# A change to a kernel

A Trainium2 kernel in raw Bass. Each change is traced through the code before it is run; then its result is given, and at the end why.

## The inputs

From the reference program:

~~~python
D_MODEL = 2048
BATCH = 1
SEQ = 256
DEPTH = 1
HEAD_DIM = 128
ATTN_Q_HEADS = 8
ATTN_KV_HEADS = 2
ATTN_GROUP = ATTN_Q_HEADS // ATTN_KV_HEADS
WINDOW = 128
ATTN_BLOCK = 128
ROPE_THETA = 10000.0
RET_HEADS = 8
RET_QK_DIM = 128
RET_V_DIM = 256
RET_CHUNK = 128
PEER_HEADS = 8
PEER_N_KEYS = 128
PEER_N_EXPERTS = PEER_N_KEYS * PEER_N_KEYS
PEER_TOPK = 16
PEER_KEY_DIM = 256
PEER_HALF_DIM = PEER_KEY_DIM // 2
PEER_TOKEN_BLOCK = 128
NORM_EPS = 1e-6
ATTN_Q_W = ATTN_Q_HEADS * HEAD_DIM
ATTN_KV_W = ATTN_KV_HEADS * HEAD_DIM
RET_QK_W = RET_HEADS * RET_QK_DIM
RET_V_W = RET_HEADS * RET_V_DIM
IN_WIDTHS = (ATTN_Q_W, ATTN_KV_W, ATTN_KV_W, RET_QK_W, RET_QK_W, RET_V_W, RET_V_W, D_MODEL, D_MODEL)
IN_WIDTH = ATTN_Q_W + 2 * ATTN_KV_W + 2 * RET_QK_W + 2 * RET_V_W + 2 * D_MODEL
D_MIX = D_MODEL
ATT_HEADS = (D_MIX // 2) // HEAD_DIM
D_ATT = ATT_HEADS * HEAD_DIM
D_RNN = D_MIX - D_ATT
RNN_BLOCKS = 8
RNN_BLOCK = D_RNN // RNN_BLOCKS
CONV_WIDTH = 4
LRU_C = 8.0
def setup_inputs(seed=0):
    out = dict(first_inputs(seed))
    for name, value in second_inputs(seed + 1).items():
        if name != "x":
            out[name + "_2"] = value
    return out
def setup_inputs(seed=0):
    import zlib
    import numpy as np
    out = dict(_drawn_inputs(seed))
    spreads = {}
    factors = {'attn_sinks': 3.276,
     'mix_norm_2': 3.021,
     'b_forget_2': 3.424,
     'q_norm_2': 8.0,
     'k_norm_2': 4.865,
     'b_rec_gate_2': 21.521,
     'b_in_gate_2': 8.0,
     'ple_norm_2': 64.0,
     'ffn_norm_2': 6.499}
    for name, (base, spread) in spreads.items():
        noise = np.random.default_rng([zlib.crc32(name.encode()), seed]).standard_normal(out[name].shape)
        drawn = base * np.exp(spread * noise) if base else spread * noise
        out[name] = __import__('jax').numpy.asarray(drawn.astype(out[name].dtype))
    for name, factor in factors.items():
        out[name] = (out[name] * factor).astype(out[name].dtype)
    return out
~~~

## The kernel

This version passes the check below. Parts that the changes do not touch are left out, as marked.

~~~python
import concourse.bass as bass
from concourse import mybir
from contextlib import ExitStack
P = 128
D = 2048
T2 = 2
KC = D // P
CH = 512
SLOTS = 4
UNIT = 4096
HEADS = 8
HD = 128
EXPERTS = 32
DE = 256
CAP = 64
PAIRS = EXPERTS // 2
MAX_ROUNDS = 2 * P // CAP
TOPK = 16
RING = 6
BATCH = 2 * TOPK
PICKS = T2 * P
EPS = 1e-6
NEG = -1e30
LOWEST = -3e38
QA, KA, VA, QR, KR, VR, GR, P1W = 0, 1024, 1280, 1536, 2560, 3584, 5632, 7680
GATE_A, GATE_R = P1W, P1W + D
Q2, K2, V2, RN2, P2W = 0, 1024, 2048, 3072, 4096
W2_F, W2_RX, W2_RG = 3072, 3080, 4104
UA, UB, UC, UD, UE, UF, UG = 0, 30, 58, 66, 74, 94, 102
QCA, QCB, QCC, QCD, QCE, QCF, QCH = 0, 15, 23, 27, 31, 41, 45
CREDITS = 4
CONST_AT = {}
CONST_W = 0
PACKED = 512
# ... lines 35 to 39 left out
CHUNK_E = [("rx", 0), ("rx", 1), ("q", 0), ("q", 1), ("k", 0), ("k", 1), ("v", 0), ("v", 1),
           ("rg", 0), ("rg", 1)]
def steps_of_first_block():
    after = {6: [("tr", QA, QA, 512)], 7: [("tr", QA + 512, QA + 512, 512)], 8: [("tr", KA, KA, 256)],
             9: [("S", 0)], 10: [("T", 0), ("V", 0), ("S", 1)], 11: [("T", 1), ("V", 1), ("S", 2)],
             12: [("T", 2), ("V", 2), ("S", 3)], 13: [("T", 3), ("V", 3)],
             15: [("tr", QR, QR, 512)], 16: [("tr", QR + 512, QR + 512, 512)],
             17: [("tr", KR, KR, 512)], 18: [("tr", KR + 512, KR + 512, 512)],
             3: [("rope", 0)], 5: [("rope", 1)], 14: [("rope", 2), ("rope", 3)],
# ... lines 49 to 60 left out
def steps_of_second_block():
    return {1: [("FL", 0)], 3: [("conv", 0)], 4: [("LG", 0)], 5: [("LG", 1), ("lru", 0)],
            6: [("FC", 0)], 7: [("qknorm", 0)], 9: [("tr", Q2, Q2, 512)],
            10: [("tr", Q2 + 512, Q2 + 512, 512)],
            11: [("qknorm", 1)], 13: [("tr", K2, K2, 512)], 14: [("tr", K2 + 512, K2 + 512, 512)],
            15: [("S", 4)], 16: [("T", 4), ("V", 4), ("S", 5)], 17: [("T", 5), ("V", 5), ("S", 6)],
            18: [("T", 6), ("V", 6), ("S", 7)], 19: [("T", 7), ("V", 7), ("gelu", 0)]}
def two_blocks(nc, A, consts, out):
    f32, u32 = mybir.dt.float32, mybir.dt.uint32
    ALU, ACT, AX = mybir.AluOpType, mybir.ActivationFunctionType, mybir.AxisListType.X
    AFTER1, AFTER2 = steps_of_first_block(), steps_of_second_block()
    ds = bass.ds
    ctx = ExitStack()
    with ctx:
        def sb(name, shape, dt=f32):
            return ctx.enter_context(nc.sbuf_tensor(name, shape, dt))
        def sem(name):
            return ctx.enter_context(nc.semaphore(name))
        H = sb("H", [P, T2, D])
        XT = sb("XT", [P, T2, D])
        XS = sb("XS", [P, T2, D])
        W = sb("W", [P, SLOTS, UNIT])
        big = sb("big", [P, 19456])
        C = sb("C", [P, CONST_W])
        gains_raw = big[:, 0:256].rearrange("p (a n) -> p a n", a=2)
        GT = sb("GT", [P, 144])
        WR = sb("WR", [P, KC, 36])
        WF = sb("WF", [P, KC, 8])
# ... lines 89 to 92 left out
        def const(name):
            return C[:, CONST_AT[name][0]:CONST_AT[name][1]]
# ... lines 95 to 104 left out
        KDEC = big[:, 15360:16384].rearrange("p (h d) -> p h d", h=8)
        IN = big[:, 18432:18944].rearrange("p (b t c) -> p b t c", b=2, t=2)
        KV = big[:, 18944:19456].rearrange("p (b e) -> p b e", b=2)
        QT = big[:, 0:4096].rearrange("p (t n) -> p t n", t=2)
        KT = big[:, 4096:6144].rearrange("p (b n) -> p b n", b=16)
        KEYS = big[:, 6144:8192].rearrange("p (b d) -> p b d", b=16)
        S = big[:, 8192:12288].rearrange("p (t b n) -> p t b n", t=2, b=16)
        HN = big[:, 12288:16384].rearrange("p (t n) -> p t n", t=2)
        GROW = big[:, 16384:18432]
        CAND = big[:, 0:2048].rearrange("p (h c) -> p h c", h=8)
        HOT = big[:, 2048:4096].rearrange("p (h b i) -> p h b i", h=8, b=16)
        PU = big[:, 4096:4608].bitcast(u32).rearrange("p (a h b) -> p a h b", a=4, h=8)
        TV = big[:, 6144:6656].rearrange("p (t h q k) -> p t h q k", t=2, h=8, q=2)
        TIU = big[:, 6656:7168].bitcast(u32).rearrange("p (t h q k) -> p t h q k", t=2, h=8, q=2)
        TIF = big[:, 7168:7680].rearrange("p (t h q k) -> p t h q k", t=2, h=8, q=2)
        BV = big[:, 7680:7936].rearrange("p (t h k) -> p t h k", t=2, h=8)
        DIAG = big[:, 18944:19456].rearrange("p (b s) -> p b s", b=4)
        PF = big[:, 18432:18944].rearrange("p (a h b) -> p a h b", a=4, h=8)
        P2 = big[:, 0:2 * P2W].rearrange("p (t n) -> p t n", t=2)
        RXP = 260
        RX = big[:, 8192:8192 + 8 * RXP].rearrange("p (b s) -> p b s", b=8)
        DECAY_A = RX[:, :, 0:256]
        WREC = big[:, 10272:11296].rearrange("p (b j) -> p b j", b=8)
        WING = big[:, 11296:12320].rearrange("p (b j) -> p b j", b=8)
        TMP = big[:, 10272:12320].rearrange("p (b s) -> p b s", b=8)
        RGATE = big[:, 12320:14368].rearrange("p (b s) -> p b s", b=8)
        IGATE = big[:, 14368:16416].rearrange("p (b s) -> p b s", b=8)
        XC = XSf[:, 0:2048].rearrange("p (b s) -> p b s", b=8)
        GELU = XSf[:, 2048:4096].rearrange("p (b s) -> p b s", b=8)
        PX = P2[:, :, RN2:P2W]
        CT = small[:, 384:640]
        SM = big[:, 16416:17440].rearrange("p (h k) -> p h k", h=4)
        PT = big[:, 17440:18464].rearrange("p (t c) -> p t c", t=2)
        PT1 = big[:, 17408:18432].rearrange("p (t c) -> p t c", t=2)
        SM1 = big[:, 16384:17408].rearrange("p (h k) -> p h k", h=4)
        XTE = XS[:, :, :].rearrange("p b (k s) -> p b k s", k=KC)
        PACK_W = PACKED + CAP
        XPA = XT[:, :, :].rearrange("p t n -> p (t n)")[:, 0:7 * PACK_W].rearrange("p (k s) -> p k s", k=7)
        XPB = big[:, 0:9 * PACK_W].rearrange("p (k s) -> p k s", k=9)
        PIN = big[:, 5184:5696].rearrange("p (t n) -> p t n", t=2)
        PINT = big[:, 5696:6208].rearrange("p (t n) -> p t n", t=2)
        HID = big[:, 6208:6464]
        SIL = big[:, 6464:6720]
        HS = big[:, 6720:7744].rearrange("p (b n) -> p b n", b=2)
        HIDT = HS[:, :, 0:256].rearrange("p b (f s) -> p b f s", f=2)
        SELT = HS[:, :, 256:512]
        SELW = big[:, 7744:8256].rearrange("p (b t s) -> p b t s", b=2, t=2)
        YS = big[:, 8256:10304]
        SELP = big[:, 8256:9280].rearrange("p (t s) -> p t s", t=2)
        iota512 = big[:, 9280:9792]
        PICK = big[:, 10304:10368].rearrange("p (t e) -> p t e", t=2)
        RANK = big[:, 10368:10436].rearrange("p (t e) -> p t e", t=2)
        CW = big[:, 10436:10504].rearrange("p (t e) -> p t e", t=2)
        COMB = CW[:, :, 0:EXPERTS]
        now_rank = big[:, 10504:10512].rearrange("p (t e) -> p t e", t=2)
        now_cw = big[:, 10512:10520].rearrange("p (t e) -> p t e", t=2)
        most, over = big[:, 10520:10521], big[:, 10521:10524]
        rounds = big[:, 10524:10525].bitcast(mybir.dt.int32)
        BEGIN = big[:, 10528:10560]
        begin = big[:, 10560:10592].bitcast(mybir.dt.int32)
        COUNT = big[:, 10592:10624]
        ONE = big[:, 10624:10752].rearrange("p (q t e) -> p q t e", q=2, t=2)
        AT = big[:, 10752:10816].rearrange("p (t e) -> p t e", t=2)
        ONE_AT = big[:, 10816:10944].rearrange("p (q t e) -> p q t e", q=2, t=2)
        PLACE = big[:, 10944:10948].rearrange("p (q t) -> p q t", q=2)
        WD = big[:, 11264:19456].rearrange("p (e f n) -> p e f n", e=2, f=2)
        WUP = big[:, 11264:15360].rearrange("p (k n) -> p k n", k=2)
        ss, rms, rstd = small[:, 0:2], small[:, 2:4], small[:, 4:6]
        mx, nmx, rs, es, rden = (small[:, 8 + 4 * j:12 + 4 * j] for j in range(5))
        STATS = small[:, 32:128].rearrange("p (g s) -> p g s", g=16)
        MV = small[:, 128:160].rearrange("p (g s) -> p g s", g=16)
        ORMS, ORSTD = small[:, 160:176], small[:, 176:192]
        hrms = small[:, 192:208].rearrange("p (t h) -> p t h", t=2)
        hrstd = small[:, 208:224].rearrange("p (t h) -> p t h", t=2)
        SPV = small[:, 224:248]
        SPZ, SPS, SPQ, SPA = (small[:, 248 + 24 * j:272 + 24 * j] for j in range(4))
        CUM = small[:, 344:360].rearrange("p (t h) -> p t h", t=2)
        LF = small[:, 360:376].rearrange("p (t h) -> p t h", t=2)
        lru_neg, lru_pos = small[:, 376:384], small[:, 0:8]
        gate_sum = small[:, 96:112].rearrange("p (t h) -> p t h", t=2)
        dots = small[:, 32:64]
        acts = small[:, 64:80]
        wts = small[:, 80:96]
        RL = small[:, 32:112].rearrange("p (t e) -> p t e", t=2)
        ML = small[:, 112:176].rearrange("p (t e) -> p t e", t=2)
        TOPV = small[:, 176:208].rearrange("p (t g e) -> p t g e", t=2, g=2)
        TOPU = small[:, 208:240].bitcast(u32).rearrange("p (t g e) -> p t g e", t=2, g=2)
        TOPF = small[:, 240:272].rearrange("p (t g e) -> p t g e", t=2, g=2)
        GEXP = small[:, 272:280].rearrange("p (t g) -> p t g", t=2)
        RSC = small[:, 280:296].rearrange("p (t g) -> p t g", t=2)
        HOT32 = small[:, 448:512].rearrange("p (t e) -> p t e", t=2)
        bank = [ctx.enter_context(nc.psum_tensor(f"bank{i}", [P, CH], f32)) for i in range(8)]
# ... lines 197 to 230 left out
        hsq_ready, hrms_ready, qk_ready = sem("hsq_ready"), sem("hrms_ready"), sem("qk_ready")
        routed, route_in, route_exp, comb_ready = (
            sem(n) for n in ("routed", "route_in", "route_exp", "comb_ready"))
        ranked, rounds_ready, sel_ready, iota_loaded = (
            sem(n) for n in ("ranked", "rounds_ready", "sel_ready", "iota_loaded"))
        places_ready, packed_mm, packed_act, packed_dve, begin_ready, windows, window_ready = (
            sem(n) for n in ("places_ready", "packed_mm", "packed_act", "packed_dve", "begin_ready", "windows",
                             "window_ready"))
        silu_ready, hid_ready, selt_mm, selt_kept, y_mm, y_act, y_dve = (
            sem(n) for n in ("silu_ready", "hid_ready", "selt_mm", "selt_kept", "y_mm", "y_act", "y_dve"))
        gu_loaded = [sem(f"gu_loaded{s}") for s in range(SLOTS)]
        dn_loaded = [sem(f"dn_loaded{e}") for e in range(2)]
        gu_used, dn_used = sem("gu_used"), sem("dn_used")
        scat_mm, scat_added, moe_done = (sem(n) for n in ("scat_mm", "scat_added", "moe_done"))
        ple_loaded, up_done, out_ready, out_stored = (
            sem(n) for n in ("ple_loaded", "up_done", "out_ready", "out_stored"))
        block = ctx.enter_context(nc.Block())
        def unit_count(u):
            return 16 * (u // SLOTS + 1)
        def slot(u, n):
            return W[:, u % SLOTS, :].rearrange("p (k n) -> p k n", n=n)
        def half_slot(half, e):
            return (2 * half + e + 2) % SLOTS
        def half_of(half, e):
            return W[:, half_slot(half, e), :].rearrange("p (g n) -> p g n", g=2)
        def packed(k):
            return XPA[:, k, 0:PACKED] if k < 7 else XPB[:, k - 7, 0:PACKED]
        def moving(half, e, k):
            return half_of(half, e)[:, :, k * DE:(k + 1) * DE]
        def down_row(n):
            b = n % RING
            return W[:, (2 + b // 2) % SLOTS, (b % 2) * D:(b % 2 + 1) * D]
        def up_row(n):
            b = n % RING
            return W[:, 1, b * D:(b + 1) * D] if b < 2 else (XT if b < 4 else XS)[:, b % 2, :]
        def group(n):
            return 4 * ((n // 2) % 2), n % 2, P * (n % 2 + 1)
        def att(n):
            return (P1, QA, KA, VA, SM1, PT1) if n < 4 else (P2, Q2, K2, V2, SM, PT)
        @block.sync
        def _(sp):
            def load(u, src, i=None, per=0, n=CH):
                if u >= SLOTS:
                    sp.wait_ge(w_used, i * per + (u - SLOTS + 1) if i is not None else u - SLOTS + 1)
                sp.dma_start(slot(u, n), src).then_inc(w_loaded[u % SLOTS], 16)
            def rows(w, k0, k, c, n=CH):
                return w.rearrange("(k p) n -> p k n", p=P)[:, k0:k0 + k, ds(c, n)]
            w_in, w_ab, w_rb, w_out = A["w_in"][0], A["w_attn_branch"][0], A["w_ret_branch"][0], A["w_out"][0]
            sp.dma_start(H[:, :, :], A["x"][0].rearrange("(t p) n -> p t n", p=P)).then_inc(x_loaded, 16)
# ... lines 280 to 297 left out
            def load_square(u0, w):
                with sp.Fori(0, 2) as i:
                    for j in range(4):
                        load(u0 + j, rows(w, 8 * (j % 2), 8, i * (2 * CH) + (j // 2) * CH), i, 4)
# ... lines 302 to 317 left out
            wg = A["w_expert_gate_2"].rearrange("o e (p k) n -> p (o e) (k n)", p=P)
            wu = A["w_expert_up_2"].rearrange("o e (p k) n -> p (o e) (k n)", p=P)
            wd = A["w_expert_down_2"].rearrange("o e (k p) n -> p (o e k) n", p=P)
            def load_half(half, e, expert):
                to = half_of(half, e)
                loaded = gu_loaded[half_slot(half, e)]
                run = slice(half * D, (half + 1) * D)
                sp.dma_start(to[:, 0:1, :], wg[:, expert, run]).then_inc(loaded, 16)
                sp.dma_start(to[:, 1:2, :], wu[:, expert, run]).then_inc(loaded, 16)
            def load_down(e, chunks):
                sp.dma_start(WD[:, e, :, :], wd[:, chunks, :]).then_inc(dn_loaded[e], 16)
            sp.wait_ge(attn_kept, 8)
            sp.wait_ge(rnn_ready, 1)
            sp.dma_start(iota512, consts[:, CONST_W:CONST_W + PACKED]).then_inc(iota_loaded, 16)
            for half in range(2):
                for e in range(2):
                    sp.wait_ge(w_used, UG - 3 + 2 * half + e)
                    load_half(half, e, slice(e, e + 1))
            sp.dma_start(PIN, A["p_2"][0, 0].rearrange("(t p) n -> p t n", p=P)).then_inc(ple_loaded, 16)
            sp.wait_ge(rounds_ready, 1)
            n_rounds = sp.value_load(rounds[0:1, 0:1], min_val=1, max_val=MAX_ROUNDS)
            sp.sem_inc(gu_used, 4)
            sp.sem_inc(dn_used, 1)
            with sp.Fori(0, n_rounds) as r:
                with sp.Fori(0, PAIRS // 2 - 1) as i:
                    for p in range(2):
                        sp.wait_ge(dn_used, r * PAIRS + i * 2 + (p + 1))
                        for e in range(2):
                            load_down(e, ds(i * 8 + (2 * p + e) * 2, 2))
                        for half in range(2):
                            sp.wait_ge(gu_used, r * (2 * PAIRS) + i * 4 + (2 * p + half + 5))
                            for e in range(2):
                                load_half(half, e, ds(i * 4 + (2 * p + 2 + e), 1))
                for pair in (PAIRS - 2, PAIRS - 1):
                    sp.wait_ge(dn_used, r * PAIRS + (pair + 1))
                    for e in range(2):
                        load_down(e, slice(4 * pair + 2 * e, 4 * pair + 2 * e + 2))
                    for half in range(2):
                        sp.wait_ge(gu_used, r * (2 * PAIRS) + (2 * pair + half + 5))
                        for e in range(2):
                            nxt = 2 * ((pair + 1) % PAIRS) + e
                            load_half(half, e, slice(nxt, nxt + 1))
            sp.wait_ge(dn_used, n_rounds * PAIRS + 1)
            sp.dma_start(WUP, A["w_ple_up_2"][0].rearrange("(k p) n -> p k n", p=P)).then_inc(ple_loaded, 16)
            w_pg = A["w_ple_gate_2"][0]
            for j in range(8):
                if j < SLOTS:
                    sp.wait_ge(gu_loaded[(UG + j) % SLOTS], n_rounds * (32 * PAIRS) + 32)
                load(UG + j, rows(w_pg, 8 * (j % 2), 8, CH * (j // 2)))
            out_t = out[0].rearrange("(t p) n -> p t n", p=P)
            for n in range(4):
                sp.wait_ge(out_ready, n + 1)
                sp.dma_start(out_t[:, :, CH * n:CH * (n + 1)], H[:, :, CH * n:CH * (n + 1)]).then_inc(out_stored, 16)
            sp.wait_ge(out_stored, 64)
        @block.gpsimd
        def _(pool):
            r = 0
            for name in ("attn_norm", "ffn_norm", "mix_norm_2", "ffn_norm_2", "ple_norm_2"):
                pool.dma_start(gains_raw[r:r + 16, 0, :], A[name].rearrange("o (k p) -> (o k) p", p=P)).then_inc(g_loaded, 16)
                r += 16
            pool.dma_start(gains_raw[0:32, 1, :], A["conv_w_2"].rearrange("o c (k p) -> (o c k) p", p=P)).then_inc(g_loaded, 16)
            r = 32
            for name in ("conv_b_2", "b_rec_gate_2", "b_in_gate_2", "lru_lambda_2"):
                pool.dma_start(gains_raw[r:r + 8, 1, :], A[name].rearrange("o (k p) -> (o k) p", p=P)).then_inc(g_loaded, 16)
                r += 8
            pool.dma_start(rowc[:, 0:8], A["attn_sinks"].to_broadcast([P, 8])).then_inc(rows_loaded, 16)
            pool.dma_start(rowc[:, 8:16], A["b_forget_2"].to_broadcast([P, 8])).then_inc(rows_loaded, 16)
            pool.dma_start(rowc[:, 16:144], A["q_norm_2"].to_broadcast([P, P])).then_inc(rows_loaded, 16)
            pool.dma_start(rowc[:, 144:272], A["k_norm_2"].to_broadcast([P, P])).then_inc(rows_loaded, 16)
            pool.dma_start(WR[:, :, 0:4], A["w_router_group_2"][0].rearrange("(p k) n -> p k n", p=P)).then_inc(rows_loaded, 16)
            pool.dma_start(WR[:, :, 4:36], A["w_router_expert_2"][0].rearrange("(p k) n -> p k n", p=P)).then_inc(rows_loaded, 16)
            pool.wait_ge(gt_ready, 2)
            pool.dma_start(GT[:, 48:64], A["ffn_norm_2"].rearrange("o (p k) -> p (o k)", p=P)).then_inc(rows_loaded, 16)
            pool.dma_start(WF[:, :, :], A["w_in_2"][0].rearrange("(k p) n -> p k n", p=P)[:, :, W2_F:W2_F + 8]).then_inc(rows_loaded, 16)
            down_t, up_t = A["peer_expert_down"][0], A["peer_expert_up"][0]
            pool.wait_ge(w_used, UE)
            pool.wait_ge(hn_ready, 2)
            for n in range(PICKS):
                if n % BATCH == 0:
                    pool.wait_ge(idx_ready, n // BATCH + 1)
                row = bass.IndirectOffsetOnAxis(idx_all[:, n // P, n % P:n % P + 1], 0)
                if n >= RING:
                    pool.wait_ge(dotted, n - RING + 1)
                pool.sem_inc(gathers, 1)
                pool.indirect_dma_start(down_row(n), None, down_t, row).then_inc(down_in[n % RING], 16)
                if n >= RING:
                    pool.wait_ge(added, n - RING + 1)
                pool.sem_inc(gathers, 1)
                pool.indirect_dma_start(up_row(n), None, up_t, row).then_inc(up_in[n % RING], 16)
            pool.wait_ge(packed_act, 8)
            pool.wait_ge(packed_dve, 8)
            pool.wait_ge(rounds_ready, 1)
            n_rounds = pool.value_load(rounds[0:1, 0:1], min_val=1, max_val=MAX_ROUNDS)
            with pool.Fori(0, n_rounds) as r:
                pool.wait_ge(begin_ready, r + 1)
                pool.sem_inc(windows, 1)
                with pool.Fori(0, PAIRS // 2) as i:
                    for p in range(2):
                        pool.wait_ge(gu_used, r * (2 * PAIRS) + i * 4 + (2 * p + 2))
                        pool.sem_inc(windows, 1)
                        for e in range(2):
                            at = pool.value_load(begin[0:1, ds(i * 4 + (2 * p + e), 1)], min_val=0, max_val=PACKED)
                            cols = slice(e * CAP, (e + 1) * CAP)
                            pool.tensor_copy(XTE[:, p, 0:7, cols], XPA[:, :, ds(at, CAP)])
                            last = pool.tensor_copy(XTE[:, p, 7:16, cols], XPB[:, :, ds(at, CAP)])
                        last.then_inc(window_ready, 1)
        @block.tensor
        def _(pe):
            turns = 0
            def xt(k, t):
                return XT[:, t, k * P:(k + 1) * P]
            def turn_norm(j):
                pe.wait_ge(xs_ready, 2 * (j + 1))
                for k in range(KC):
                    if k >= 4:
                        pe.wait_ge(xt_dve if k % 2 else xt_act, 8 * j + (k - 4) // 2 + 1)
                    for t in range(T2):
                        last = pe.transpose(bank[4 + k % 4][:, t * P:(t + 1) * P], XS[:, t, k * P:(k + 1) * P], ident)
                    last.then_inc(x_turned, 1)
                pe.wait_ge(xt_act, 8 * (j + 1))
                pe.wait_ge(xt_dve, 8 * (j + 1))
            def wait_unit(u, i=None, per=0):
                pe.wait_ge(w_loaded[u % SLOTS], i * (16 * per // SLOTS) + unit_count(u) if i is not None else unit_count(u))
            def wait_set(q, i=None):
                pe.wait_ge(set_free, i * 4 + (2 * q + 2) if i is not None else 2 * q + 2)
            def unit_natural(u, ps, lhs, k0, kn, first, last_unit, i=None, per=0):
                wait_unit(u, i, per)
                w = slot(u, CH)
                for t in range(T2):
                    for k in range(kn):
                        mm = pe.matmul(ps[t][:, :], lhs(k0 + k, t), w[:, k, :],
                                       start=first and k == 0, stop=last_unit and k == kn - 1)
                mm.then_inc(w_used, 1)
            def chunk_turned(u, ps, i=None, per=0):
                wait_unit(u, i, per)
                wait_unit(u + 1, i, per)
                for b in range(4):
                    o = ps[b // 2][:, (b % 2) * 256:(b % 2 + 1) * 256].rearrange("p (t s) -> p t s", t=2)
                    for k in range(KC):
                        mm = pe.matmul(o, slot(u + k // 8, CH)[:, k % 8, b * P:(b + 1) * P],
                                       XT[:, :, k * P:(k + 1) * P], start=k == 0, stop=k == KC - 1)
                mm.then_inc(w_used, 2)
            def square(u0, q0, lhs):
                with pe.Fori(0, 2) as i:
                    for c in range(2):
                        q, u = q0 + c, u0 + 2 * c
                        wait_set(q, i)
                        ps = bank[2 * (q % 2):2 * (q % 2) + 2]
                        for j in range(2):
                            unit_natural(u + j, ps, lhs, 8 * j, 8, j == 0, j == 1, i, 4)
            def turn(buf, src, n):
                nonlocal turns
                pe.wait_ge(attn_kept, scored_so_far) if scored_so_far else None
                for c in range(0, n, 256):
                    if turns >= 4:
                        pe.wait_ge(turn_kept, turns - 3)
                    for t in range(T2):
                        for b in range(2):
                            at = src + c + b * P
                            last = pe.transpose(bank[4 + turns % 4][:, (2 * t + b) * P:(2 * t + b + 1) * P],
                                                buf[:, t, at:at + P], ident)
                    last.then_inc(turned, 1)
                    turns += 1
            scored_so_far = 0
            def scores(n):
                nonlocal scored_so_far
                buf, cq, ck, _, _, _ = att(n)
                h0, t, nk = group(n)
                pe.wait_ge(turn_kept, turns)
# ... lines 487 to 490 left out
                for hh in range(4):
                    h = h0 + hh
                    o = bank[4 + hh // 2][:, (hh % 2) * 256:(hh % 2) * 256 + nk]
                    kcol = ck + (h0 // 4 * P if n < 4 else h * P)
                    keys = buf[:, 0:2, kcol:kcol + P] if nk > P else buf[:, 0, kcol:kcol + P]
                    mm = pe.matmul(o.rearrange("p (t s) -> p t s", s=P) if nk > P else o,
                                   buf[:, t, cq + h * P:cq + (h + 1) * P], keys, start=True, stop=n < 4)
                    if n >= 4:
                        mm = pe.matmul(o, const("sel")[:, h * P:(h + 1) * P], CT[:, 0:nk], start=False, stop=True)
                mm.then_inc(scored, 1)
                scored_so_far = n + 1
            def turn_probs(n):
                _, _, _, _, sm, _ = att(n)
                h0, t, nk = group(n)
                pe.wait_ge(probs_ready, n + 1)
                for kt in range(nk // P):
                    for hh in range(4):
                        last = pe.transpose(bank[6 + kt][:, hh * P:(hh + 1) * P], sm[:, hh, kt * P:(kt + 1) * P], ident)
                last.then_inc(probs_turned, 1)
            def values(n):
                buf, _, _, cv, _, pt = att(n)
                h0, t, nk = group(n)
                pe.wait_ge(probs_kept, n + 1)
                nt = nk // P
                if n < 4:
                    v = cv + h0 // 4 * P
                    for kt in range(nt):
                        mm = pe.matmul(bank[4][:, :], buf[:, kt, v:v + P], pt[:, kt, :], start=kt == 0, stop=kt == nt - 1)
                else:
                    for hh in range(4):
                        v = cv + (h0 + hh) * P
                        for kt in range(nt):
                            mm = pe.matmul(bank[4][:, hh * P:(hh + 1) * P], buf[:, kt, v:v + P],
                                           pt[:, kt, hh * P:(hh + 1) * P], start=kt == 0, stop=kt == nt - 1)
                mm.then_inc(attended, 1)
# ... lines 526 to 698 left out
            pe.wait_ge(places_ready, 1)
            for k in range(KC):
                if k >= 4:
                    pe.wait_ge(packed_dve if k % 2 else packed_act, (k - 4) // 2 + 1)
                for t in range(T2):
                    mm = pe.matmul(bank[4 + k % 4][:, :], XS[:, t, k * P:(k + 1) * P], SELP[:, t, :],
                                   start=t == 0, stop=t == 1)
                mm.then_inc(packed_mm, 1)
            pe.wait_ge(packed_act, 8)
            pe.wait_ge(packed_dve, 8)
            pe.wait_ge(rounds_ready, 1)
            n_rounds = pe.value_load(rounds[0:1, 0:1], min_val=1, max_val=MAX_ROUNDS)
            def scatter(n, buf, y, added_at):
                pe.wait_ge(y_dve if n % 2 else y_act, y)
                for t in range(T2):
                    pe.wait_ge(scat_added, added_at + t)
                    pe.matmul(bank[t][:, :], SELT[:, buf, t * P:(t + 1) * P], YS[:, n * CH:(n + 1) * CH],
                              start=True, stop=True).then_inc(scat_mm, 1)
            with pe.Fori(0, n_rounds) as r:
                with pe.Fori(0, PAIRS // 2) as i:
                    for p in range(2):
                        y, added_at = r * (2 * PAIRS) + i * 4 + (2 * p + 1), r * (8 * PAIRS) + i * 16 + (8 * p + 7)
                        pe.wait_ge(window_ready, r * PAIRS + i * 2 + (p + 1))
                        pe.wait_ge(hid_ready, r * PAIRS + i * 2 + (p + 1))
                        for half in range(2):
                            for e in range(2):
                                pe.wait_ge(gu_loaded[half_slot(half, e)], r * (32 * PAIRS) + i * 64 + 32 * (p + 1))
                            for k in range(8):
                                for e in range(2):
                                    lo, hi = e * CAP, (e + 1) * CAP
                                    mm = pe.matmul(bank[2][lo:hi, :], XTE[:, p, 8 * half + k, lo:hi], moving(half, e, k),
                                                   start=half == 0 and k == 0, stop=half == 1 and k == 7)
                            mm.then_inc(gu_used, 1)
                        for n in range(3):
                            scatter(n, 1 - p, y + n // 2, added_at + 2 * n)
                        pe.wait_ge(sel_ready, r * (PAIRS + 1) + i * 2 + (p + 1))
                        for t in range(T2):
                            pe.transpose(bank[3][:, 256 + t * P:256 + (t + 1) * P], SELW[:, p, t, :], ident)
                        pe.wait_ge(hid_ready, r * PAIRS + i * 2 + (p + 2))
                        for f in range(2):
                            last = pe.transpose(bank[3][:, f * P:(f + 1) * P], HID[:, f * P:(f + 1) * P], ident)
                        last.then_inc(selt_mm, 1)
                        scatter(3, 1 - p, y + 1, added_at + 6)
                        pe.wait_ge(selt_kept, r * PAIRS + i * 2 + (p + 1))
                        for e in range(2):
                            pe.wait_ge(dn_loaded[e], r * (16 * PAIRS) + i * 32 + 16 * (p + 1))
                        for n in range(4):
                            for f in range(2):
                                for e in range(2):
                                    lo, hi = e * CAP, (e + 1) * CAP
                                    mm = pe.matmul(bank[4 + n][lo:hi, :], HIDT[:, p, f, lo:hi], WD[:, e, f, n * CH:(n + 1) * CH],
                                                   start=f == 0, stop=f == 1)
                            mm.then_inc(dn_used if n == 3 else y_mm, 1)
            for n in range(4):
                scatter(n, 1, n_rounds * (2 * PAIRS) + (n // 2 + 1), n_rounds * (8 * PAIRS) + (2 * n + 7))
            turn_norm(4)
            pe.wait_ge(ple_loaded, 32)
            turn(PIN, 0, 256)
            pe.wait_ge(turn_kept, turns)
            for n in range(4):
                q = QCH + n
                if n >= 2:
                    pe.wait_ge(out_ready, n - 1)
                for t in range(T2):
                    for k in range(2):
                        mm = pe.matmul(bank[4 + 2 * (n % 2) + t][:, :], PINT[:, t, k * P:(k + 1) * P],
                                       WUP[:, k, n * CH:(n + 1) * CH], start=k == 0, stop=k == 1)
                mm.then_inc(up_done, 1)
                wait_set(q)
                for j in range(2):
                    u = UG + 2 * n + j
# ... lines 770 to 776 left out
        def _(act):
            def root_mean_square(ready, value, done):
                act.wait_ge(ready, value)
                for t in range(T2):
                    act.activation(XS[:, t, :], H[:, t, :], ACT.Square, accum_out=ss[:, t:t + 1])
                act.drain()
                act.activation(rms, ss, ACT.Sqrt, scale=1.0 / D, bias=eps).then_inc(done, 1)
            def keep_norm(j):
                for k in range(0, KC, 2):
                    act.wait_ge(x_turned, KC * j + k + 1)
                    act.activation(XT[:, :, k * P:(k + 1) * P], bank[4 + k % 4][:, 0:256].rearrange("p (t s) -> p t s", t=2),
                                   ACT.Copy, scale=GT[:, 16 * j + k:16 * j + k + 1]).then_inc(xt_act, 1)
            turns = 0
            def keep_turned(buf, dst, n):
                nonlocal turns
                for c in range(0, n, 256):
                    act.wait_ge(turned, turns + 1)
                    act.activation(buf[:, :, dst + c:dst + c + 256],
                                   bank[4 + turns % 4][:, :].rearrange("p (t s) -> p t s", t=2), ACT.Copy).then_inc(turn_kept, 1)
                    turns += 1
            def exps(n):
                _, _, _, _, sm, _ = att(n)
                _, _, nk = group(n)
                act.wait_ge(scores_ready, n + 1)
                for hh in range(4):
                    act.activation(sm[:, hh, 0:nk], sm[:, hh, 0:nk], ACT.Exp, bias=nmx[:, hh:hh + 1],
                                   accum_out=rs[:, hh:hh + 1]).then_inc(exp_ready, 1)
                if n < 4:
                    act.activation(es, es, ACT.Exp).then_inc(exp_ready, 1)
                else:
                    act.activation(es, nmx, ACT.Copy).then_inc(exp_ready, 1)
            def keep_probs(n):
                _, _, _, _, _, pt = att(n)
                _, _, nk = group(n)
                act.wait_ge(probs_turned, n + 1)
                for kt in range(nk // P):
                    last = act.activation(pt[:, kt, :], bank[6 + kt][:, :], ACT.Copy)
                    if kt == nk // P - 1:
                        last.then_inc(probs_kept, 1)
            def keep_attended(n):
                buf, cq, _, _, _, _ = att(n)
                h0, t, _ = group(n)
                act.wait_ge(attended, n + 1)
                act.activation(buf[:, t, cq + h0 * P:cq + h0 * P + CH], bank[4][:, :], ACT.Copy).then_inc(attn_kept, 1)
            act.wait_ge(c_loaded, 16)
            root_mean_square(x_loaded, 16, rms_ready)
# ... lines 823 to 864 left out
            with act.Fori(0, 2) as i:
                for c in range(2):
                    act.wait_ge(w_used, i * 4 + (UD + 2 * c + 2))
                    for half in range(2):
                        act.activation(QT[:, :, ds(i * (2 * CH) + (c * CH + half * 256), 256)].rearrange("p t (b n) -> p b t n", b=2),
                                       bank[2 * ((QCD + c) % 2) + half][:, :].rearrange("p (b t s) -> p b t s", b=2, t=2),
                                       ACT.Copy).then_inc(set_free, 1)
# ... lines 872 to 879 left out
            def gate_exps(g):
                act.wait_ge(best_ready, g + 1)
                gates = gate_all[:, g // 4, (g % 4) * BATCH:(g % 4 + 1) * BATCH]
                act.activation(gates, gates, ACT.Exp).then_inc(gate_exp, 1)
# ... lines 884 to 902 left out
            for c, (kind, n) in enumerate(CHUNK_E):
                q = QCE + c
                for half in range(2):
                    if half:
                        act.wait_ge(w_used, UE + 2 * c + 2)
                        for t in range(T2):
                            ps = bank[2 * (q % 2) + t]
                            pair = ps[:, :].rearrange("p (b s) -> p b s", b=2)
                            if kind == "rx":
                                o = act.activation(RX[:, 4 * n + 2 * t:4 * n + 2 * t + 2, 4:RXP], pair, ACT.Copy)
                            elif kind == "rg":
                                o = act.activation(GELU[:, 4 * n + 2 * t:4 * n + 2 * t + 2, :], pair, ACT.Gelu_apprx_tanh)
                            else:
                                at = {"q": Q2, "k": K2, "v": V2}[kind] + n * CH
# ... lines 917 to 962 left out
            act.wait_ge(rounds_ready, 1)
            n_rounds = act.value_load(rounds[0:1, 0:1], min_val=1, max_val=MAX_ROUNDS)
            with act.Fori(0, n_rounds) as r:
                with act.Fori(0, PAIRS // 2) as i:
                    for p in range(2):
# ... lines 968 to 971 left out
                        for n in (0, 2):
                            act.wait_ge(y_mm, r * (3 * PAIRS) + i * 6 + (3 * p + n + 1))
                            act.activation(YS[:, n * CH:(n + 1) * CH], bank[4 + n][:, :], ACT.Copy).then_inc(y_act, 1)
            root_mean_square(moe_done, 1, rms_ready)
            keep_norm(4)
            keep_turned(PINT, 0, 256)
            for n in range(4):
                act.wait_ge(w_used, UG + 2 * n + 2)
                if n >= 2:
                    act.wait_ge(out_ready, n - 1)
                for t in range(T2):
                    act.activation(XSf[:, (2 * (n % 2) + t) * CH:(2 * (n % 2) + t + 1) * CH],
                                   bank[2 * ((QCH + n) % 2) + t][:, :], ACT.Sigmoid).then_inc(set_free, 1)
        @block.vector
        def _(dve):
            TT, TS, STT = dve.tensor_tensor, dve.tensor_scalar, dve.scalar_tensor_tensor
# ... lines 988 to 1014 left out
            def prepare(n):
# ... lines 1016 to 1044 left out
                TT(sm[:, :, 0:nk], sm[:, :, 0:nk], rden.unsqueeze(2).to_broadcast([P, 4, nk]), ALU.mult).then_inc(probs_ready, 1)
            dve.sem_inc(set_free, CREDITS)
            dve.wait_ge(c_loaded, 16)
            dve.wait_ge(g_loaded, 10 * 16)
# ... lines 1049 to 1115 left out
            def add_square(u0, q0):
                with dve.Fori(0, 2) as i:
                    for c in range(2):
                        dve.wait_ge(w_used, i * 4 + (u0 + 2 * c + 2))
                        for t in range(T2):
                            h = H[:, t, ds(i * (2 * CH) + c * CH, CH)]
                            TT(h, bank[2 * ((q0 + c) % 2) + t][:, :], h, ALU.add).then_inc(set_free, 1)
            add_square(UC, QCC)
# ... lines 1124 to 1127 left out
            def choose(g):
                t, h0 = g // 4, 2 * (g % 4)
                hs = slice(h0, h0 + 2)
                blocks = [(h, q) for h in range(h0, h0 + 2) for q in range(2)]
                dve.wait_ge(s_kept, g + 1)
# ... lines 1133 to 1200 left out
            def keep_sum(t):
                dve.wait_ge(added, P * (t + 1))
                for c in range(4):
                    h = H[:, t, c * CH:(c + 1) * CH]
                    last = TT(h, bank[4 * t + c][:, :], h, ALU.add)
                return last
# ... lines 1207 to 1232 left out
            for u in range(20):
                for step in AFTER2.get(u, ()):
                    if step[0] == "FL":
# ... lines 1236 to 1263 left out
                        dve.drain()
                        dve.sem_inc(sp_done, 1)
                    elif step[0] == "conv":
                        dve.wait_ge(set_free, CREDITS + 2 * (QCE + 2))
                        for k in (3, 2, 1, 0):
# ... lines 1269 to 1274 left out
                            dve.drain()
                        dve.sem_inc(conv_ready, 1)
                    elif step[0] == "lru":
                        dve.wait_ge(decay_ready, 8)
# ... lines 1279 to 1317 left out
            add_square(UF, QCF)
            dve.sem_inc(hid_ready, 1)
            dve.sem_inc(scat_added, 8)
            dve.sem_inc(y_act, 2)
            dve.sem_inc(y_dve, 2)
            dve.memset(RL[:, :, 4:8], LOWEST)
            scale_norm(3)
# ... lines 1325 to 1353 left out
            dve.drain()
            dve.sem_inc(route_in, 1)
            dve.wait_ge(route_exp, 1)
            dve.tensor_reduce(RSC[:, :, 1], GEXP, AX, ALU.add)
# ... lines 1358 to 1376 left out
            dve.memset(CW[:, :, EXPERTS:EXPERTS + 2], 0.0)
            dve.memset(SELT[:, 1, :], 0.0)
            dve.memset(YS[:, 1536:2048], 0.0)
            dve.memset(XPA[:, :, PACKED:], 0.0)
            dve.memset(XPB[:, :, PACKED:], 0.0)
            dve.drain()
            dve.sem_inc(comb_ready, 1)
            dve.wait_ge(ranked, 1)
            ranks = bank[5][:, 0:2 * EXPERTS].rearrange("p (t e) -> p t e", t=2)
# ... lines 1386 to 1415 left out
            dve.drain()
            dve.sem_inc(rounds_ready, 1)
            for k in range(1, KC, 2):
                dve.wait_ge(packed_mm, k + 1)
                TS(packed(k), bank[4 + k % 4][:, :], GT[:, 48 + k:49 + k], None, ALU.mult).then_inc(packed_dve, 1)
            n_rounds = dve.value_load(rounds[0:1, 0:1], min_val=1, max_val=MAX_ROUNDS)
            def select(buf, rank, weight, e0):
                for e in range(2):
                    for t in range(T2):
                        TS(SELW[:, buf, t, e * CAP:(e + 1) * CAP], iota, rank[:, t, e0 + e:e0 + e + 1],
                           weight[:, t, e0 + e:e0 + e + 1], ALU.is_equal, ALU.mult)
                dve.drain()
                dve.sem_inc(sel_ready, 1)
            def add_rows(at):
                for n in range(4):
                    for t in range(T2):
                        dve.wait_ge(scat_mm, at + (2 * n + t + 1))
                        h = H[:, t, n * CH:(n + 1) * CH]
                        TT(h, bank[t][:, :], h, ALU.add).then_inc(scat_added, 1)
            with dve.Fori(0, n_rounds) as r:
                select(0, RANK, CW, 0)
                with dve.Fori(0, PAIRS // 2) as i:
                    dve.tensor_copy(now_rank, RANK[:, :, ds(i * 4 + 2, 4)])
                    dve.tensor_copy(now_cw, CW[:, :, ds(i * 4 + 2, 4)])
                    dve.drain()
                    for p in range(2):
                        dve.wait_ge(silu_ready, r * PAIRS + i * 2 + (p + 1))
                        TT(HID, SIL, bank[2][:, DE:CH], ALU.mult).then_inc(hid_ready, 1)
                        add_rows(r * (8 * PAIRS) + i * 16 + 8 * p)
                        select(1 - p, now_rank, now_cw, 2 * p)
                        for n in (1, 3):
                            if n == 1:
                                dve.wait_ge(y_mm, r * (3 * PAIRS) + i * 6 + (3 * p + 2))
                            else:
                                dve.wait_ge(dn_used, r * PAIRS + i * 2 + (p + 2))
                            dve.tensor_copy(YS[:, n * CH:(n + 1) * CH], bank[4 + n][:, :]).then_inc(y_dve, 1)
                dve.wait_ge(window_ready, r * PAIRS + PAIRS)
                TS(RANK[:, :, :], RANK[:, :, :], -float(CAP), None, ALU.add)
                TS(BEGIN, BEGIN, float(CAP), float(PACKED), ALU.add, ALU.min)
                dve.drain()
                dve.tensor_copy(begin, BEGIN)
                dve.drain()
                dve.sem_inc(begin_ready, 1)
            add_rows(n_rounds * (8 * PAIRS))
            dve.drain()
            dve.sem_inc(moe_done, 1)
            scale_norm(4)
            for n in range(4):
                dve.wait_ge(set_free, CREDITS + 2 * (QCH + n + 1))
                dve.wait_ge(up_done, n + 1)
                x = XSf[:, 2 * (n % 2) * CH:2 * (n % 2 + 1) * CH].rearrange("p (t n) -> p t n", t=2)
                for t in range(T2):
                    TT(x[:, t, :], x[:, t, :], bank[4 + 2 * (n % 2) + t][:, :], ALU.mult)
                dve.drain()
                h = H[:, :, n * CH:(n + 1) * CH]
                TT(h, h, x, ALU.add).then_inc(out_ready, 1)
def constants():
    import numpy as np
    c = np.zeros((P, CONST_W + PACKED), np.float32)
    c[:, CONST_W:] = np.arange(PACKED)[None, :]
    def put(name, value):
        a, b = CONST_AT[name]
        c[:, a:b] = value
# ... lines 1479 to 1500 left out
INPUTS = ["x", "attn_norm", "w_in", "attn_sinks", "w_attn_branch", "w_ret_branch", "w_out", "ffn_norm",
# ... lines 1502 to 1504 left out
          "ffn_norm_2", "w_router_group_2", "w_router_expert_2", "w_expert_gate_2", "w_expert_up_2",
          "w_expert_down_2", "ple_norm_2", "w_ple_gate_2", "w_ple_up_2"]
def kernel(**inputs):
    import numpy as np
# ... lines 1509 to 1512 left out
    for name in INPUTS:
        a = np.ascontiguousarray(inputs[name])
        arrays["in_" + name] = a
        aps[name] = nc.dram_tensor("in_" + name, a.shape, mybir.dt.from_np(a.dtype), kind="ExternalInput").ap()
    arrays["consts"] = constants()
    consts = nc.dram_tensor("consts", (P, CONST_W + PACKED), mybir.dt.float32, kind="ExternalInput").ap()
    out = nc.dram_tensor("out", (1, 2 * P, D), mybir.dt.float32, kind="ExternalOutput").ap()
# ... lines 1520 to 1523 left out
~~~

## The check

Each version is built for the chip and then run in the instruction-level simulator with its race detector on. The run must end, and the outputs must be finite and agree with the reference within bounds. A version can fail by a data race, a semaphore race, a deadlock, NaN or inf, wrong values, a read of memory that it has not written, or a refusal by the build. The simulator fills memory that was never written with NaN and refuses most reads of bytes that still belong to an earlier tile.

## Change 1, to the kernel above

~~~diff
--- before.py
+++ after.py
@@ -168,7 +168,7 @@
         ONE_AT = big[:, 10816:10944].rearrange("p (q t e) -> p q t e", q=2, t=2)
         PLACE = big[:, 10944:10948].rearrange("p (q t) -> p q t", q=2)
         WD = big[:, 11264:19456].rearrange("p (e f n) -> p e f n", e=2, f=2)
-        WUP = big[:, 11264:15360].rearrange("p (k n) -> p k n", k=2)
+        WUP = big[:, 0:4096].rearrange("p (k n) -> p k n", k=2)
         ss, rms, rstd = small[:, 0:2], small[:, 2:4], small[:, 4:6]
         mx, nmx, rs, es, rden = (small[:, 8 + 4 * j:12 + 4 * j] for j in range(5))
         STATS = small[:, 32:128].rearrange("p (g s) -> p g s", g=16)
@@ -242,8 +242,8 @@
         dn_loaded = [sem(f"dn_loaded{e}") for e in range(2)]
         gu_used, dn_used = sem("gu_used"), sem("dn_used")
         scat_mm, scat_added, moe_done = (sem(n) for n in ("scat_mm", "scat_added", "moe_done"))
-        ple_loaded, up_done, out_ready, out_stored = (
-            sem(n) for n in ("ple_loaded", "up_done", "out_ready", "out_stored"))
+        ple_loaded, up_loaded, up_done, out_ready, out_stored = (
+            sem(n) for n in ("ple_loaded", "up_loaded", "up_done", "out_ready", "out_stored"))
         block = ctx.enter_context(nc.Block())
         def unit_count(u):
             return 16 * (u // SLOTS + 1)
@@ -329,6 +329,8 @@
             sp.wait_ge(attn_kept, 8)
             sp.wait_ge(rnn_ready, 1)
             sp.dma_start(iota512, consts[:, CONST_W:CONST_W + PACKED]).then_inc(iota_loaded, 16)
+            for e in range(2):
+                load_down(e, slice(2 * e, 2 * e + 2))
             for half in range(2):
                 for e in range(2):
                     sp.wait_ge(w_used, UG - 3 + 2 * half + e)
@@ -337,33 +339,32 @@
             sp.wait_ge(rounds_ready, 1)
             n_rounds = sp.value_load(rounds[0:1, 0:1], min_val=1, max_val=MAX_ROUNDS)
             sp.sem_inc(gu_used, 4)
-            sp.sem_inc(dn_used, 1)
             with sp.Fori(0, n_rounds) as r:
                 with sp.Fori(0, PAIRS // 2 - 1) as i:
                     for p in range(2):
-                        sp.wait_ge(dn_used, r * PAIRS + i * 2 + (p + 1))
-                        for e in range(2):
-                            load_down(e, ds(i * 8 + (2 * p + e) * 2, 2))
                         for half in range(2):
                             sp.wait_ge(gu_used, r * (2 * PAIRS) + i * 4 + (2 * p + half + 5))
                             for e in range(2):
                                 load_half(half, e, ds(i * 4 + (2 * p + 2 + e), 1))
+                        sp.wait_ge(dn_used, r * PAIRS + i * 2 + (p + 1))
+                        for e in range(2):
+                            load_down(e, ds(i * 8 + (2 * p + 2 + e) * 2, 2))
                 for pair in (PAIRS - 2, PAIRS - 1):
-                    sp.wait_ge(dn_used, r * PAIRS + (pair + 1))
-                    for e in range(2):
-                        load_down(e, slice(4 * pair + 2 * e, 4 * pair + 2 * e + 2))
+                    nxt = (pair + 1) % PAIRS
                     for half in range(2):
                         sp.wait_ge(gu_used, r * (2 * PAIRS) + (2 * pair + half + 5))
                         for e in range(2):
-                            nxt = 2 * ((pair + 1) % PAIRS) + e
-                            load_half(half, e, slice(nxt, nxt + 1))
-            sp.wait_ge(dn_used, n_rounds * PAIRS + 1)
-            sp.dma_start(WUP, A["w_ple_up_2"][0].rearrange("(k p) n -> p k n", p=P)).then_inc(ple_loaded, 16)
+                            load_half(half, e, slice(2 * nxt + e, 2 * nxt + e + 1))
+                    sp.wait_ge(dn_used, r * PAIRS + (pair + 1))
+                    for e in range(2):
+                        load_down(e, slice(4 * nxt + 2 * e, 4 * nxt + 2 * e + 2))
             w_pg = A["w_ple_gate_2"][0]
             for j in range(8):
                 if j < SLOTS:
                     sp.wait_ge(gu_loaded[(UG + j) % SLOTS], n_rounds * (32 * PAIRS) + 32)
                 load(UG + j, rows(w_pg, 8 * (j % 2), 8, CH * (j // 2)))
+            for e in range(2):
+                sp.wait_ge(dn_loaded[e], n_rounds * (16 * PAIRS) + 16)
             out_t = out[0].rearrange("(t p) n -> p t n", p=P)
             for n in range(4):
                 sp.wait_ge(out_ready, n + 1)
@@ -421,6 +422,9 @@
                             pool.tensor_copy(XTE[:, p, 0:7, cols], XPA[:, :, ds(at, CAP)])
                             last = pool.tensor_copy(XTE[:, p, 7:16, cols], XPB[:, :, ds(at, CAP)])
                         last.then_inc(window_ready, 1)
+            pool.wait_ge(window_ready, n_rounds * PAIRS)
+            pool.sem_inc(windows, 1)
+            pool.dma_start(WUP, A["w_ple_up_2"][0].rearrange("(k p) n -> p k n", p=P)).then_inc(up_loaded, 16)
         @block.tensor
         def _(pe):
             turns = 0
@@ -710,14 +714,17 @@
             n_rounds = pe.value_load(rounds[0:1, 0:1], min_val=1, max_val=MAX_ROUNDS)
             def scatter(n, buf, y, added_at):
                 pe.wait_ge(y_dve if n % 2 else y_act, y)
+                if n == 1:
+                    pe.wait_ge(y_act, y + 1)
+                    pe.wait_ge(y_dve, y + 1)
                 for t in range(T2):
                     pe.wait_ge(scat_added, added_at + t)
-                    pe.matmul(bank[t][:, :], SELT[:, buf, t * P:(t + 1) * P], YS[:, n * CH:(n + 1) * CH],
+                    pe.matmul(bank[6 * (n % 2) + t][:, :], SELT[:, buf, t * P:(t + 1) * P], YS[:, n * CH:(n + 1) * CH],
                               start=True, stop=True).then_inc(scat_mm, 1)
             with pe.Fori(0, n_rounds) as r:
                 with pe.Fori(0, PAIRS // 2) as i:
                     for p in range(2):
-                        y, added_at = r * (2 * PAIRS) + i * 4 + (2 * p + 1), r * (8 * PAIRS) + i * 16 + (8 * p + 7)
+                        y, added_at = r * (2 * PAIRS) + i * 4 + (2 * p + 1), r * (8 * PAIRS) + i * 16 + (8 * p + 5)
                         pe.wait_ge(window_ready, r * PAIRS + i * 2 + (p + 1))
                         pe.wait_ge(hid_ready, r * PAIRS + i * 2 + (p + 1))
                         for half in range(2):
@@ -743,6 +750,8 @@
                         for e in range(2):
                             pe.wait_ge(dn_loaded[e], r * (16 * PAIRS) + i * 32 + 16 * (p + 1))
                         for n in range(4):
+                            if n >= 2:
+                                pe.wait_ge(scat_added, added_at + (n + 8))
                             for f in range(2):
                                 for e in range(2):
                                     lo, hi = e * CAP, (e + 1) * CAP
@@ -750,9 +759,10 @@
                                                    start=f == 0, stop=f == 1)
                             mm.then_inc(dn_used if n == 3 else y_mm, 1)
             for n in range(4):
-                scatter(n, 1, n_rounds * (2 * PAIRS) + (n // 2 + 1), n_rounds * (8 * PAIRS) + (2 * n + 7))
+                scatter(n, 1, n_rounds * (2 * PAIRS) + (n // 2 + 1), n_rounds * (8 * PAIRS) + (2 * n + 5))
             turn_norm(4)
-            pe.wait_ge(ple_loaded, 32)
+            pe.wait_ge(ple_loaded, 16)
+            pe.wait_ge(up_loaded, 16)
             turn(PIN, 0, 256)
             pe.wait_ge(turn_kept, turns)
             for n in range(4):
@@ -1431,7 +1441,7 @@
                     for t in range(T2):
                         dve.wait_ge(scat_mm, at + (2 * n + t + 1))
                         h = H[:, t, n * CH:(n + 1) * CH]
-                        TT(h, bank[t][:, :], h, ALU.add).then_inc(scat_added, 1)
+                        TT(h, bank[6 * (n % 2) + t][:, :], h, ALU.add).then_inc(scat_added, 1)
             with dve.Fori(0, n_rounds) as r:
                 select(0, RANK, CW, 0)
                 with dve.Fori(0, PAIRS // 2) as i:
@@ -1447,7 +1457,7 @@
                             if n == 1:
                                 dve.wait_ge(y_mm, r * (3 * PAIRS) + i * 6 + (3 * p + 2))
                             else:
-                                dve.wait_ge(dn_used, r * PAIRS + i * 2 + (p + 2))
+                                dve.wait_ge(dn_used, r * PAIRS + i * 2 + (p + 1))
                             dve.tensor_copy(YS[:, n * CH:(n + 1) * CH], bank[4 + n][:, :]).then_inc(y_dve, 1)
                 dve.wait_ge(window_ready, r * PAIRS + PAIRS)
                 TS(RANK[:, :, :], RANK[:, :, :], -float(CAP), None, ALU.add)
~~~

### Trace

1. Hunks in order.
- `WUP` moves from `big[:, 11264:15360]` to `big[:, 0:4096]`.
- New semaphore `up_loaded`.
- SP issues pair 0's `load_down` before the rounds are known.
- SP drops `sp.sem_inc(dn_used, 1)`, reorders its loop so that each trip fetches the next pair's down weights, drops the `WUP` load, and waits on `dn_loaded` before the output.
- Pool waits for its last window, increments `windows`, and loads `WUP`.
- `scatter` uses banks 0, 1 for even n and 6, 7 for odd n, with extra `y_act`/`y_dve` waits at n == 1. `added_at` starts at 5 instead of 7.
- Down matmuls n = 2, 3 wait on `scat_added`.
- The tail `scatter` base drops from 7 to 5, and PE waits `ple_loaded` 16 plus `up_loaded` 16.
- `add_rows` reads the new banks. The DVE's `dn_used` wait drops by one.

2. Down-load indices. The first loads take chunks 0:2 and 2:4, which is pair 0. In the loop, `ds(i * 8 + (2 * p + 2 + e) * 2, 2)` starts at 8i+4p+4+2e, which is 4(2i+p+1)+2e. At i=0, p=0 that is 4 and 6 (pair 1); at i=3, p=1 it is 32 and 34 (pair 8); at i=6, p=1 it is 56 and 58 (pair 14). The static trips load pair 15, then pair 0 again. Gate and up loads keep their indices: `2 * nxt + e` equals the old value.

3. `dn_used` and `dn_loaded`. Only PE now increments `dn_used`, once per pair. After pair 2i+p of round r it is 16r+2i+p+1, exactly what SP waits for before overwriting `WD`, and what DVE waits for before copying bank 7. The old DVE target was one higher because of the removed seed. PE's `dn_loaded[e]` target is 16 at pair 0, 32 at pair 1, and 256r+32i+16(p+1) in general; the preloaded copy supplies the first 16. Each `dn_loaded[e]` has one load in flight, since the next follows `dn_used`, which follows PE's wait. The wrapped load after the last round brings the total to 256·n_rounds+16, the value SP waits for at the end. All printed `dn_used` waits have been adjusted.

4. Does the early `WD` load overwrite live data? It writes `big[:, 11264:19456]` after `attn_kept` 8 and `rnn_ready` 1. Aliases in the second block are `WING`, `TMP`, `RGATE`, `IGATE`, `SM` and `PT`. `SM` and `PT` are last read by PE for group 7; `attended` then lets ACT make the eighth `attn_kept` increment, which closes those. `P2` lies at 0:8192, below the write. `RGATE`, `IGATE` and `TMP` belong to the recurrence. Its last instructions, and the operand that the output square reads for it, are left out. `GELU` sits in `XS`, outside `big`. The routing buffers from `PICK` through `PLACE` end at 10948, below 11264, and `SELW`, `SELP`, `iota512` are lower still. Nothing printed reads the region in between; the recurrence result's placement remains unseen.

5. `WUP` at 0:4096. This overlaps `XPB` (0:5184), which DVE and ACT fill before the rounds and only Pool reads afterwards. Pool had waited `packed_act` 8 and `packed_dve` 8. The new `pool.wait_ge(window_ready, n_rounds * PAIRS)` equals the 16 increments per round. Could an earlier copy still be reading when it passes? The Trainium skill says each Q7 core takes instructions in order and that completion needs all eight cores, so the last copy's increment covers the earlier copies. `PIN`, `PINT` and `HID` lie from 5184 up. PE reads `WUP` after `up_loaded` 16; `ple_loaded` 16 is now only `PIN`. A plain Pool-issued copy to SBUF without cast is legal. No printed wait uses `windows`.

6. Are banks 6 and 7 free when odd scatters write them? With g the global pair, they hold outputs n = 2, 3 of pair g-1. y is 2g+1, and both `y_act` and `y_dve` start at 2. After pair g-1, each stands at 2g+2, two copies per pair. The n == 1 waits for y+1 = 2g+2 on both therefore cover the ACT copy of bank 6 and the DVE copy of bank 7. At g=0 the target is 2, met by the seed, and the earlier `packed` reads of banks 6, 7 are closed by PE's waits for 8 and 8. In the tail the targets are 32·n_rounds+2, the final count.

7. Scatter reuse. Scatter s = 2n+t now reuses the bank of s-4, so it needs 8g+s-3 adds, and with the seed of 8 that is 8g+s+5, the new base. At g=0, s=0 to 3 need 5 to 8, already there; s=4 needs 9, the first add; s=7 needs 12, which includes the add from bank 7 for s=3. At g=1, s=0 needs 13, five adds, covering s=4 of the preceding pair, which used bank 0. `add_rows` reads `bank[6 * (n % 2) + t]` in the same order, so `scat_mm` targets hold.

8. Down matmul into bank 6 waits for `added_at + 10` = 8g+15: seven adds in this pair, through s=6, the last user of bank 6. For bank 7 the target is 8g+16, all eight. Banks 4, 5 were emptied before `scatter(1)` passed. Different engines therefore never overlap on 6 or 7.

9. Is there a cycle? In pair g, PE does gate/up matmuls, scatters 0 to 2, transposes, scatter 3, then downs. Scatter 1 waits for DVE's bank 7 copy of pair g-1, which needs only `dn_used` already signalled. Scatter 2 waits for adds of this pair's first scatters; DVE reaches `add_rows` after `silu_ready` and HID, both dependent on the gate/up matmuls already issued. Down n=2 waits for adds of scatter 3, already issued. DVE then selects and copies n=1 and n=3, which wait on downs n=1 and n=3. SP loads the next gate halves on `gu_used`, then waits `dn_used`; PE's pair needs only weights loaded in the preceding trip. No cycle appears.

10. Semaphore seeding. `gu_used` still receives 4 from SP and PE increments. Pool's first wait (2) precedes any window, and PE cannot increment without `window_ready`, so only SP's seed can meet it. SP's wait for 5 follows its own increment. That ordering did not depend on the removed `dn_used` seed.

11. Tail. `turn_norm(4)` writes banks 4 to 7 after `xs_ready` from `scale_norm(4)`, which DVE issues after its final adds and drain. Banks 6 and 7 are then read out. `W` slots for the last gate are guarded by the unchanged `gu_loaded` waits.

12. The counts and bank handovers all agree. The riskiest new access is the early `WD` write, closed for attention by `sp.wait_ge(attn_kept, 8)` and, as far as printed lines show, for the recurrence by `sp.wait_ge(rnn_ready, 1)`. The forecast is a pass, with the residual risk a race there against an unseen recurrence read.

Verdict before the run: it passes the check (chance of passing: 83 in 100).

### Result

The version passed the check. It also gave the right result on a Trainium2 chip.

## Why change 1 passed

A near version failed with a data race:

~~~text
PsumBankConflict: PSUM bank conflict (core 0): DVE READ(bank6) and the earlier PE WRITE(bank6) both use PSUM bank 6, partitions 0-31, and nothing orders them: the earlier instruction is PE instruction #3588 and engine DVE is only synchronized with PE instructions through #3578.
Prior Instruction I-7691 :  PE Matmult wait:S[scat_added]>=R[PE_tmp_7644] out=[dt.float32@bank6_set:[[512, 64], [1, 512]]] in=[dt.float32@big_set+12288:[[19456, 128], [1, 512]], dt.float32@big_set+6720:[[19456, 128], [1, 64]]] start_tensor_calc=True stop_tensor_calc=False tile_size=(128, 64) tile_position=(0, 0) 
[cut]
~~~

From that version to this one:

~~~diff
--- before.py
+++ after.py
@@ -243,6 +243,6 @@
         gu_used, dn_used = sem("gu_used"), sem("dn_used")
         scat_mm, scat_added, moe_done = (sem(n) for n in ("scat_mm", "scat_added", "moe_done"))
-        ple_loaded, up_done, out_ready, out_stored = (
-            sem(n) for n in ("ple_loaded", "up_done", "out_ready", "out_stored"))
+        ple_loaded, up_loaded, up_done, out_ready, out_stored = (
+            sem(n) for n in ("ple_loaded", "up_loaded", "up_done", "out_ready", "out_stored"))
         block = ctx.enter_context(nc.Block())
         def unit_count(u):
@@ -424,5 +424,6 @@
                         last.then_inc(window_ready, 1)
             pool.wait_ge(window_ready, n_rounds * PAIRS)
-            pool.dma_start(WUP, A["w_ple_up_2"][0].rearrange("(k p) n -> p k n", p=P)).then_inc(ple_loaded, 16)
+            pool.sem_inc(windows, 1)
+            pool.dma_start(WUP, A["w_ple_up_2"][0].rearrange("(k p) n -> p k n", p=P)).then_inc(up_loaded, 16)
         @block.tensor
         def _(pe):
@@ -714,4 +715,7 @@
             def scatter(n, buf, y, added_at):
                 pe.wait_ge(y_dve if n % 2 else y_act, y)
+                if n == 1:
+                    pe.wait_ge(y_act, y + 1)
+                    pe.wait_ge(y_dve, y + 1)
                 for t in range(T2):
                     pe.wait_ge(scat_added, added_at + t)
@@ -748,5 +752,5 @@
                         for n in range(4):
                             if n >= 2:
-                                pe.wait_ge(scat_added, added_at + (2 * n + 1))
+                                pe.wait_ge(scat_added, added_at + (n + 8))
                             for f in range(2):
                                 for e in range(2):
@@ -758,5 +762,6 @@
                 scatter(n, 1, n_rounds * (2 * PAIRS) + (n // 2 + 1), n_rounds * (8 * PAIRS) + (2 * n + 5))
             turn_norm(4)
-            pe.wait_ge(ple_loaded, 32)
+            pe.wait_ge(ple_loaded, 16)
+            pe.wait_ge(up_loaded, 16)
             turn(PIN, 0, 256)
             pe.wait_ge(turn_kept, turns)
~~~

Odd scatters now share banks 6 and 7 with down outputs n = 2 and 3. The easiest break is a down matmul overwriting bank 6 before the DVE has added the scatter rows there.

`pe.wait_ge(scat_added, added_at + (n + 8))` prevents it. With g the global pair, added_at is 8g+5 and the seed is 8. For n = 2 the target is 8g+15, the seventh add of the pair, s = 6, last user of bank 6. For n = 3 it is 8g+16, all eight.

The near version had `added_at + (2 * n + 1)`. For n = 2 that is 8g+10, only two adds. Its message names a PE matmul that waits on `scat_added`, writes partitions 0-63 of bank 6 and reads `big` at 12288, which is `WD` chunk n = 2. Counting matmuls and no separate waits, ten back from #3588 (nine between) puts #3578 at scatter s = 6. In the rounds the DVE reads bank 6 only for the adds s = 2 and s = 6, and the first `scat_added` wait of `scatter(3, ...)`, 8g+11, already covers s = 2. So the DVE read is the add of s = 6, `TT(h, bank[6 * (n % 2) + t][:, :], h, ALU.add)`.

The rule is in the message and the Trainium skill's PSUM page: engines must be ordered per bank and quadrant. The skill reports a hardware error for such a collision; no chip run of the near version is shown.

The trace in hindsight. Step 8 decided it: its 8g+15 and 8g+16 recount correctly as seven and eight adds.

Step 4 is false in "Aliases in the second block are `WING`, `TMP`, `RGATE`, `IGATE`, `SM` and `PT`": `WREC` spans 10272:11296, so `WD` from 11264 also covers its last 32 columns.

Step 4 rested on left-out recurrence lines, and step 11 on the left-out `scale_norm`. The result settles the doubt about an unseen recurrence read for this run. Step 12 ranked the early `WD` load as riskiest, while the near version broke on bank 6.

To carry over. When a change makes two producers share PSUM banks, convert each wait target into the number of completed reads, seed included, and check that it covers the last read of that bank before the overwrite.
